# A change to a kernel

A Trainium2 kernel in raw Bass. Each change is traced through the code before it is run; then its result is given, and at the end why.

## The inputs

From the reference program:

~~~python
D_MODEL = 1024
BATCH = 1
SEQ = 512
DEPTH = 2
N_A = DEPTH // 2
N_B = DEPTH - N_A
EPS = 1e-6
D_FF = ((8 * D_MODEL + 3 * 256 - 1) // (3 * 256)) * 256
SSM_EXPAND = 2
D_INNER = SSM_EXPAND * D_MODEL
SSM_HEADDIM = 64
SSM_HEADS = D_INNER // SSM_HEADDIM
SSM_STATE = 128
SSM_GROUPS = 4
SSM_HPG = SSM_HEADS // SSM_GROUPS
CONV_W = 4
SSD_CHUNK = 256
D_XBC = D_INNER + 2 * SSM_GROUPS * SSM_STATE
D_SSM_IN = D_INNER + D_XBC + SSM_HEADS
NSA_HEADS = 16
NSA_KV_HEADS = 4
NSA_GROUP = NSA_HEADS // NSA_KV_HEADS
NSA_HEAD_DIM = 64
CMP_BLOCK = 32
CMP_STRIDE = 16
CMP_HIDDEN = 256
SEL_BLOCK = 64
N_SEL = 16
WINDOW = 512
Q_BLOCK = 128
N_BRANCH = 3
D_NSA_Q = NSA_HEADS * NSA_HEAD_DIM + NSA_HEADS * N_BRANCH
D_KV = 6 * NSA_KV_HEADS * NSA_HEAD_DIM
ROPE_THETA = 500000.0
ROT_DIMS = NSA_HEAD_DIM // 4
DEPTH_2 = 1
CHUNK = 64
GDN_HEADS = 4
GDN_HEAD_DIM = 128
GDN_WIDTH = GDN_HEADS * GDN_HEAD_DIM
GDN_CONV = 4
SB_HEADS = 8
SB_HEAD_DIM = 64
SB_WIDTH = SB_HEADS * SB_HEAD_DIM
def setup_inputs(seed=0):
    out = dict(first_inputs(seed))
    for name, value in second_inputs(seed + 1).items():
        if name != "x":
            out[name + "_2"] = value
    return out
def setup_inputs(seed=0):
    import zlib
    import numpy as np
    out = dict(_drawn_inputs(seed))
    spreads = {}
    factors = {'cmp_pos_k': 6.69,
     'norm_mix_pre_2': 4.022,
     'gdn_norm_w_2': 59.022,
     'norm_mix_post_2': 19.195,
     'norm_ffn_pre_2': 54.252,
     'norm_ffn_post_2': 103.796}
    for name, (base, spread) in spreads.items():
        noise = np.random.default_rng([zlib.crc32(name.encode()), seed]).standard_normal(out[name].shape)
        drawn = base * np.exp(spread * noise) if base else spread * noise
        out[name] = __import__('jax').numpy.asarray(drawn.astype(out[name].dtype))
    for name, factor in factors.items():
        out[name] = (out[name] * factor).astype(out[name].dtype)
    return out
~~~

## The kernel

This version passes the check below. Parts that the changes do not touch are left out, as marked.

~~~python
from contextlib import ExitStack, contextmanager
import numpy as np
import concourse.bass as bass
from concourse import mybir
ALU = mybir.AluOpType
ACT = mybir.ActivationFunctionType
AX = mybir.AxisListType
F32 = mybir.dt.float32
F32R = mybir.dt.float32r
BF16 = mybir.dt.bfloat16
P = 128
T = 512
D = 1024
KC = D // P
TT = T // P
EPS = 1e-6
D_FF, D_INNER, SSM_HEADS, SSM_GROUPS = 2816, 2048, 32, 4
XS_TILES = D_INNER // P
# ... lines 19 to 21 left out
SEG = [(0, 512), (512, 384), (896, 256), (1152, 128)]
NEG = -1e30
def swiglu_units(layer):
    w_in, w_out, groups = f"ffn_w_in.{layer}", f"ffn_w_out.{layer}", [(0, 8), (8, 8), (16, 6)]
    hidden = [[(w_in, 0, KC, c0 + (g0 + t) * P, P) for t in range(n) for c0 in (0, D_FF)] for g0, n in groups]
    outs = [[(w_out, g0, n, o * P, P) for o in range(KC)] for g0, n in groups]
    return hidden[0] + hidden[1] + outs[0] + hidden[2] + outs[1] + outs[2]
def relu2_units():
    hidden = [[("w_ff1_2.0", 0, KC, (8 * g + t) * P, P) for t in range(8)] for g in range(4)]
    outs = [[("w_ff2_2.0", 8 * g, 8, o * P, P) for o in range(KC)] for g in range(4)]
    return hidden[0] + hidden[1] + outs[0] + hidden[2] + outs[1] + hidden[3] + outs[2] + outs[3]
def unit_list():
    units, at = [], {}
    def part(name, more):
        at[name] = len(units)
# ... lines 37 to 63 left out
COLS = {}
def column_list():
    cols = [("c", 8), ("mod_b0", 48), ("kv_mod_b", 16), ("mod_b1", 48), ("conv_w", 4 * 24), ("conv_b", 24),
# ... lines 67 to 72 left out
    at = 0
    for name, w in cols:
        COLS[name] = (at, w)
        at += w
    return at
NCOLS = column_list()
# ... lines 79 to 84 left out
        self.eng, self.sem, self.n, self.more = eng, sem, 0, 0
# ... lines 86 to 94 left out
def loop(eng, count, links, per):
    with eng.Fori(0, count) as i:
        start = links.n if links else 0
        if links:
            links.more = i * per
        yield i
    if links:
        assert links.n - start == per, (links.n - start, per)
        links.n, links.more = start + count * per, 0
def build(nc, dram):
    units, at = unit_list()
    NU = len(units)
    with ExitStack() as ctx:
        def sem(name):
            return ctx.enter_context(nc.semaphore(name))
        def sbuf(name, width, dt=F32, scope=ctx, parts=P):
            return scope.enter_context(nc.sbuf_tensor(name, [parts, width], dt))
        def bank(name):
            return ctx.enter_context(nc.psum_tensor(name, [P, T], F32))
        cols = sbuf("cols", NCOLS)
# ... lines 115 to 127 left out
        h_hi = sbuf("h_hi", KC * T, F32R)
        h_lo = sbuf("h_lo", KC * T, F32R)
# ... lines 130 to 134 left out
        G = [G0, G1]
        B45, B4, B5 = two_banks("B45")
        B67, B6, B7 = two_banks("B67")
# ... lines 138 to 165 left out
        splits, k = {}, 0
# ... lines 167 to 171 left out
        outputs, k = {}, 0
# ... lines 173 to 181 left out
        def S(name):
            if name not in _s:
                _s[name] = sem(name)
            return _s[name]
        def load_unit(sp, i, j, wait=True):
# ... lines 187 to 189 left out
        def prep(act, u, i=0):
            s = u % SLOTS
            if u >= NU:
                return
            act.wait_ge(raw_ready[s], i * 16 + 16 * (u // SLOTS + 1))
            if u >= SLOTS:
                act.wait_ge(unit_done, i * SLOTS + u - SLOTS + 1)
            act.activation(w_hi[s][:, :], raw[s][:, :], ACT.Identity).then_inc(hi_done, 1)
# ... lines 198 to 203 left out
        def product(pe, u, hi, lo, i=0, out=None, m=P, blocks=range(KC), src=0, inc=True):
            s = u % SLOTS
            out = G[u % 2] if out is None else out
            pe.wait_ge(lo_done, i * SLOTS + u + 1)
            n = 0
            for k in blocks:
                c = slice((src + n) * T, (src + n + 1) * T)
                for q, (a, b) in enumerate(((w_hi, hi), (w_hi, lo), (w_lo, hi))):
                    ins = pe.matmul(out[0:m, :], a[s][:, k * P:k * P + m], b[:, c],
                                    start=(n == 0 and q == 0), stop=(n == len(blocks) - 1 and q == 2))
                n += 1
            if inc:
                ins.then_inc(unit_done, 1)
# ... lines 217 to 228 left out
        def unit_ready(eng, u, i=0):
            eng.wait_ge(unit_done, i * SLOTS + u + 1)
        def mod_load(act, g, i=0):
            g = i + g
            act.wait_ge(mod_used, g)
            act.dma_start(mod_w[:, :], dram["modw"][bass.ds(g * P, P), :]).then_inc(mod_ready, 16)
        def mod_first_load(act, g):
            act.dma_start(mod_first[g][:, :], dram["modw"][g * P:(g + 1) * P, :]).then_inc(mod_first_ready[g], 16)
# ... lines 237 to 252 left out
        def mod_sum(v, link, g, i=0):
            g = i + g
            src = mod_w[:, :]
            v.wait_ge(mod_ready, g * 16 - 112)
            v.wait_ge(mod_reduced, g)
            link(v.tensor_scalar(mod_acc[:, :], src[:, 0:MODW], csil[:, 0:1], None, ALU.mult))
            for k in range(1, KC):
                ins = v.scalar_tensor_tensor(mod_acc[:, :], src[:, k * MODW:(k + 1) * MODW], csil[:, k:k + 1],
                                             mod_acc[:, :], ALU.mult, ALU.add)
                if k < KC - 1:
                    link(ins)
            ins.then_inc(mod_used, 1)
        def mod_reduce(pe, g, i=0):
            g = i + g
            pe.wait_ge(mod_used, g + 1)
            for b in range(2):
                ins = pe.matmul(modp[:, bass.ds(g * 2 + b, 1)] if not isinstance(g, int) else modp[:, 2 * g + b:2 * g + b + 1],
                                mod_acc[:, b * P:(b + 1) * P], ones1, start=True, stop=True)
            ins.then_inc(mod_reduced, 1)
        def mod_bias(v, g0, n, count):
            v.wait_ge(mod_reduced, count)
            b0 = COLS["mod_b0"][0]
            v.tensor_tensor(mod[:, 2 * g0:2 * (g0 + n)], modp[:, 2 * g0:2 * (g0 + n)],
                            cols[:, b0 + 2 * g0:b0 + 2 * (g0 + n)], ALU.add).then_inc(mod_done, 1)
# ... lines 277 to 282 left out
        def stat_square(act, q, src):
            if q >= 2:
                act.wait_ge(sq_used, q - 1)
            act.activation(sq[:, (q % 2) * T:(q % 2 + 1) * T], src, ACT.Square).then_inc(sq_done, 1)
# ... lines 287 to 298 left out
        def inverse_root(act, n, width, free):
# ... lines 300 to 305 left out
            act.activation(NRM[:, :], diag[:, :], ACT.Exp, scale=-0.5).then_inc(rb_done, 1)
        def h_vector(v, n, k0, bcol, dst=None, late=None):
            hi, lo = dst or (h_hi, h_lo)
            v.wait_ge(rb_done, n + 1)
            for i in range(KC + 1):
# ... lines 311 to 317 left out
                if i:
# ... lines 319 to 321 left out
                    v.scalar_tensor_tensor(lo[:, j * T:(j + 1) * T], tn[:, (k % 2) * T:(k % 2 + 1) * T], bcol(j),
                                           hi[:, j * T:(j + 1) * T].bitcast(F32), ALU.add,
                                           ALU.subtract).then_inc(hl_done, 1)
# ... lines 325 to 340 left out
        def part_low(v, k, dst, i, hi=None):
            hi = u_hi[u_lo.index(dst)] if hi is None else hi
            v.wait_ge(hh_done, k + 1)
            v.tensor_tensor(dst[:, i * T:(i + 1) * T], tn[:, (k % 2) * T:(k % 2 + 1) * T],
                            hi[:, i * T:(i + 1) * T].bitcast(F32), ALU.subtract).then_inc(hl_done, 1)
        def add_output(v, u, count, dst, first, i=0):
            unit_ready(v, u, i)
            if first:
                v.tensor_copy(dst, G[u % 2][:, :]).then_inc(yo_done, 1)
            else:
                v.tensor_tensor(dst, dst, G[u % 2][:, :], ALU.add).then_inc(yo_done, 1)
# ... lines 352 to 360 left out
        def post_sum(v, name, o):
# ... lines 362 to 365 left out
            v.tensor_tensor(diag[:, :], diag[:, :], sq[:, (o % 2) * T:(o % 2 + 1) * T], ALU.add).then_inc(ysum_done, 1)
# ... lines 367 to 369 left out
        def residual_tensor(pe, name):
            p = posts[name]
            pe.wait_ge(ln_v_done, norms[name][0])
            for part, (src, ready, count) in enumerate(((diag[:, :], ysum_done, 6 * p + 6), (sq[:, T:2 * T], ysq_done, 8 * p + 8))):
                pe.wait_ge(ready, count)
                pe.matmul(STAT[:, :], onesf, src, start=(part == 0), stop=(part == 1)).then_inc(ystat_done, 1)
        def residual_vector(v, link, name, gate, nth):
            n, q0 = norms[name]
            gate_times_gain(v, link, name, gate, nth) if gate is not None else link(v.tensor_copy(amul[:, :], col(name, n=8)))
            v.wait_ge(rb_done, n + 1)
            for i in range(KC):
                c = slice(i * T, (i + 1) * T)
                link(v.scalar_tensor_tensor(y[:, c], y[:, c], amul[:, i:i + 1], NRM[:, :], ALU.mult, ALU.mult))
                v.tensor_tensor(x[:, c], x[:, c], y[:, c], ALU.add).then_inc(x_done, 1)
# ... lines 384 to 390 left out
        def ffn_steps(groups, per):
# ... lines 392 to 395 left out
            order.append(("O", len(groups) - 1))
            for kind, g in order:
                steps.append((kind, g, groups[g], u))
# ... lines 399 to 405 stand in the diff
                u1, m0 = u0 + du, mod_at(mods, hidden, outs)
                if kind == "H":
                    body = SLOTS // per
                    if outs:
                        pe.wait_ge(yo_done, y0 + outs)
                    def step(j, i=0, started=0):
                        for e in range(started, per):
# ... lines 413 to 416 left out
                            else:
                                pe.wait_ge(sa_done, i * body + sa0(k0) + hidden + j)
# ... lines 419 to 430 left out
                    else:
                        with loop(pe, n // body, None, 0) as i:
                            for j in range(body):
                                step(j, i)
                    hidden += n
                else:
                    pe.wait_ge(hl_done, k0 + sum(groups[:g + 1]))
                    pe.wait_ge(tn_done, k0 + hidden)
                    pe.wait_ge(sa_done, sa0(k0) + hidden + 1)
                    with loop(pe, 2, None, 0) as i:
# ... lines 441 to 448 stand in the diff
            for kind, g, n, du in ffn_steps(groups, per):
                u1, m0 = u0 + du, mod_at(mods, hidden, outs)
                if kind == "H":
                    body = SLOTS // per
                    with loop(act, n // body, None, 0) as i:
                        for j in range(body):
                            if mods is not None:
                                mod_load(act, m0 + j, i * body)
                            for e in range(per):
                                prep(act, u1 + j * per + e + 2, i)
                            k = k0 + hidden + j
                            unit_ready(act, u1 + j * per, i)
                            s = slice((k % 2) * T, (k % 2 + 1) * T)
                            act.activation(sq[:, s], G[(u1 + j * per) % 2][:, :],
                                           ACT.Silu if per == 2 else ACT.Relu).then_inc(sa_done, 1)
                            act.wait_ge(tn_done, i * body + k + 1)
                            act.activation(u_hi[g % 2][:, bass.ds(i * (body * T) + j * T, T)], tn[:, s],
                                           ACT.Identity).then_inc(hh_done, 1)
                    hidden += n
                else:
                    if g == len(groups) - 1:
                        for j in range(KC):
                            prep(act, u1 + j + 2)
                            if j >= 2:
                                post_square(act, name, j - 2, y0 + outs)
                        for j in range(KC - 2, KC):
                            post_square(act, name, j, y0 + outs)
# ... lines 476 to 484 stand in the diff
            for kind, g, n, du in ffn_steps(groups, per):
                u1, m0 = u0 + du, mod_at(mods, hidden, outs)
                if kind == "H":
                    body = SLOTS // per
                    with loop(v, n // body, link, 7 * body if mods is not None else 0) as i:
                        for j in range(body):
                            if mods is not None:
                                mod_sum(v, link, m0 + j, i * body)
                            k = k0 + hidden + j
                            s = slice((k % 2) * T, (k % 2 + 1) * T)
                            v.wait_ge(sa_done, i * body + sa0(k0) + hidden + j + 2)
                            v.wait_ge(hl_done, i * body + k - 1)
                            if per == 2:
                                unit_ready(v, u1 + j * per + 1, i)
                                v.tensor_tensor(tn[:, s], sq[:, s], G[(u1 + 1) % 2][:, :], ALU.mult).then_inc(tn_done, 1)
                            else:
                                v.tensor_tensor(tn[:, s], sq[:, s], sq[:, s], ALU.mult).then_inc(tn_done, 1)
                            v.wait_ge(hh_done, i * body + k + 1)
                            d = bass.ds(i * (body * T) + j * T, T)
                            v.tensor_tensor(u_lo[g % 2][:, d], tn[:, s], u_hi[g % 2][:, d].bitcast(F32),
                                            ALU.subtract).then_inc(hl_done, 1)
                    hidden += n
                elif g == len(groups) - 1:
                    for j in range(KC):
                        add_output(v, u1 + j, 0, y[:, j * T:(j + 1) * T], False)
                        if j >= 2:
# ... lines 511 to 520 stand in the diff
        u_hi, u_lo = [], []
        for i in range(2):
            u_hi.append(sbuf(f"u_hi{i}", KC * T, F32R, scope=ffn))
            u_lo.append(sbuf(f"u_lo{i}", KC * T, F32R, scope=ffn))
# ... lines 525 to 567 left out
        def rope_vector(v, link, src, turned, dst, fin):
            link(v.tensor_tensor(dst, src, rope[:, 0:T], ALU.mult))
            link(v.tensor_tensor(diag[:, :], turned, rope[:, T:2 * T], ALU.mult))
            v.tensor_tensor(dst, dst, diag[:, :], ALU.add).then_inc(fin, 1)
        def nsa_kv_tensor(pe):
            def aux(t):
# ... lines 574 to 576 left out
                src = sq[:, (t % 2) * T:(t % 2 + 1) * T]
                if t // 2 % 2 == 0:
                    pe.matmul((B4, B5)[t % 2][:, :], perm, src, start=True, stop=True).then_inc(aux_mm, 1)
# ... lines 580 to 634 left out
        def nsa_load(act):
            for name, dst in (("rope", rope), ("cw2", cw2)):
                act.dma_start(dst[:, :], dram[name]).then_inc(att_in, 16)
        def nsa_kv_scalar(act, link):
            act.dma_start(cw1[:, :], dram["cw1"][0:P, :]).then_inc(w1_ready, 16)
# ... lines 640 to 660 left out
            act.activation(gsig, G[ug % 2][0:48, :], ACT.Sigmoid).then_inc(gate_a, 1)
            for c in range(2):
                act.wait_ge(cmp_mm, c + 1)
                if c == 0:
                    act.dma_start(cw1[:, :], dram["cw1"][P:2 * P, :]).then_inc(w1_ready, 16)
                link(act.activation(hb[:, 0:2], B7[:, 0:2], ACT.Identity))
                for hh in range(2):
                    act.activation(hid[:, (2 * c + hh) * 124:(2 * c + hh + 1) * 124], B6[:, hh * 124:(hh + 1) * 124],
                                   ACT.Silu, bias=hb[:, hh:hh + 1]).then_inc(hid_done, 1)
        def nsa_kv_vector(v, link):
# ... lines 671 to 683 left out
            for t in range(4, 12):
# ... lines 685 to 689 left out
                else:
                    dst = vsel if t < 8 else vwin
                    v.tensor_copy(dst[:, :].rearrange("p (s c) -> p s c", s=TT)[:, :, (t % 2) * P:(t % 2 + 1) * P],
                                  (B4, B5)[t % 2][:, :].rearrange("p (s c) -> p s c", s=TT)).then_inc(kv_done, 1)
# ... lines 694 to 1274 left out
        def sb_scalar(act, link):
# ... lines 1276 to 1284 left out
            for n in range(9):
# ... lines 1286 to 1290 left out
                if n:
# ... lines 1292 to 1294 left out
                    act.activation(e, e, ACT.Exp).then_inc(ea_done, 1)
# ... lines 1296 to 1298 left out
        def heads_out(act, t):
            act.wait_ge(bo_mm, 2 * t + 2)
            act.activation(yb_hi[:, t * T:(t + 1) * T], G[0][:, :], ACT.Identity).then_inc(bo_hi, 1)
        def sb_vector(v, link):
            for t in range(8, 12):
                v.wait_ge(b_aux, t - 7)
                v.tensor_copy(s_vt[:, :].rearrange("p (s c) -> p s c", s=TT)[:, :, (t - 8) * P:(t - 7) * P],
                              (B4, B5)[t % 2][:, :].rearrange("p (s c) -> p s c", s=TT)).then_inc(bt_done, 1)
            def low(t):
                v.wait_ge(bo_hi, t + 1)
                v.tensor_tensor(yb_lo[:, t * T:(t + 1) * T], G[0][:, :], yb_hi[:, t * T:(t + 1) * T].bitcast(F32),
                                ALU.subtract).then_inc(bo_lo, 1)
# ... lines 1311 to 1360 left out
        def sc_scalar(act):
            k0 = splits["sc"]
            for t in range(4):
                for e in range(3):
                    prep(act, uC + 3 * t + e + 2)
                    if e == 0:
# ... lines 1367 to 1369 left out
                        act.activation(sq[:, (t % 2) * T:(t % 2 + 1) * T], G[(uC + 3 * t) % 2][:, :], ACT.Identity).then_inc(cx_done, 1)
                part_high(act, k0 + t, yc_hi, t)
        def sc_vector(v, link):
            k0 = splits["sc"]
            for t in range(4):
# ... lines 1375 to 1387 left out
                v.tensor_tensor(s, s, G[(uC + 3 * t + 2) % 2][:, :], ALU.mult).then_inc(tn_done, 1)
# ... lines 1389 to 1391 left out
        def mix_tensor(pe):
# ... lines 1393 to 1406 left out
            for o in range(KC):
                if o == 0:
                    pe.wait_ge(sg_done, 24)
                if o >= 2:
                    pe.wait_ge(yo_done, outputs["out2"] + o - 1)
                product(pe, uO2 + o, u_hi[0], u_lo[0])
        def mix_scalar(act):
            k0 = splits["mix2"]
            for o in range(KC):
                for b in range(3):
# ... lines 1417 to 1421 left out
                    act.activation(mod_w[:, b * T:(b + 1) * T], G[n % 2][:, :], ACT.Sigmoid).then_inc(sg_done, 1)
# ... lines 1423 to 1431 left out
        def mix_vector(v, link):
            k0 = splits["mix2"]
            for o in range(KC):
# ... lines 1435 to 1439 left out
                for b in range(3):
# ... lines 1441 to 1445 left out
                    if b == 1:
                        v.tensor_tensor(s, s, extra, ALU.add).then_inc(mg_done, 1)
                        v.wait_ge(mg_done, o + 1)
                v.tensor_tensor(s, s, extra, ALU.add).then_inc(tn_done, 1)
# ... lines 1450 to 1455 left out
        cbm = sbuf("cbm", SSM_GROUPS * 1280, scope=ssm)
        seg = sbuf("seg", 2 * 1280, scope=ssm)
        dtok = sbuf("dtok", TT * SSM_HEADS, scope=ssm)
        atok = sbuf("atok", TT * SSM_HEADS, scope=ssm)
        nega = sbuf("nega", 2 * KC * T - 7680 - 256, scope=ssm)
        ybuf = sbuf("ybuf", XS_TILES * T, scope=ssm)
        with ExitStack() as early:
            bc = sbuf("bc", 8 * T, scope=early)
        acsb = sbuf("acsb", 4 * T, scope=ssm)
        xss = sbuf("xss", 2 * T, scope=ssm)
        xdt = [sbuf(f"xdt{i}", T, scope=ssm) for i in range(2)]
        dts, cv, zs = seg[0:SSM_HEADS, 0:3 * T], tn, sq
        ssm.close()
        conv_done, cs_done, dt_v, dt_a, dt_t = S("conv_done"), S("cs_done"), S("dt_v"), S("dt_a"), S("dt_t")
        cb_mm, cb_done, acs_out, acs_in = S("cb_mm"), S("cb_done"), S("acs_out"), S("acs_in")
        seg_done, exp_done, m_done, zs_done = S("seg_done"), S("exp_done"), S("m_done"), S("zs_done")
        xt_mm, xdt_done, y_mm, y_done, y2_done = S("xt_mm"), S("xdt_done"), S("y_mm"), S("y_done"), S("y2_done")
        ub, ux = at["ssm_bc"], at["ssm_xz"]
        def conv(v, link, src, out, name, i0, taps, bias, fin, dyn=None):
            def w(k):
                a = COLS[name][0] + k
                if dyn is None:
                    return cols[:, a + taps * i0:a + taps * i0 + 1]
                return cols[:, bass.ds(dyn * taps + a, 1)]
            if bias is None:
                link(v.tensor_scalar(out, src, w(taps - 1), None, ALU.mult))
            else:
                link(v.tensor_scalar(out, src, w(taps - 1), bias, ALU.mult, ALU.add))
            for d in range(1, taps):
                ins = v.scalar_tensor_tensor(out[:, d:T], src[:, 0:T - d], w(taps - 1 - d), out[:, d:T],
                                             ALU.mult, ALU.add)
                if d < taps - 1:
                    link(ins)
            ins.then_inc(fin, 1)
        def ssm_tensor(pe):
            product_pair(pe, 0, h_hi, h_lo, 0, m=(SSM_HEADS, P))
            for t in range(8):
# ... lines 1493 to 1495 left out
                if u >= 3:
                    pe.wait_ge(conv_done, t - 1)
# ... lines 1498 to 1502 left out
            for n, src in enumerate((dts[:, T:2 * T], dts[:, 2 * T:3 * T])):
                for s in range(TT):
                    ins = pe.transpose(B4[:, n * P + s * 32:n * P + s * 32 + 32], src[:, s * P:(s + 1) * P],
# ... lines 1506 to 1508 left out
            for g in range(SSM_GROUPS):
                pe.wait_ge(cs_done, 5 + g)
                if g:
                    pe.wait_ge(cb_done, 4 * g)
                for s, (o, w) in enumerate(SEG):
                    dst = (B5, B6, B4, NRM)[s][:, 0:w]
# ... lines 1515 to 1531 stand in the diff
                pe.wait_ge(cb_done, 16)
                for s, (o, w) in enumerate(SEG):
                    for hh in range(2):
                        ins = pe.matmul(Y[j][64 * hh:64 * hh + 64, s * P:T],
                                        xdt[j][:, s * P + 64 * hh:s * P + 64 * hh + 64],
                                        seg[:, hh * 1280 + o:hh * 1280 + o + w],
                                        start=(s == 0), stop=(s == 3))
# ... lines 1539 to 1555 stand in the diff
            sums(1)
            sums(2)
            for o in range(2 * KC):
                g = o // KC
                pe.wait_ge(hl_done, splits["ssm"] + KC * (g + 1))
# ... lines 1561 to 1566 stand in the diff
            prep(act, 2)
            log_exp_tables(act)
            act.activation(nega[0:32, 0:1], col("a_log", parts=32), ACT.Exp).then_inc(dt_a, 1)
            act.wait_ge(dt_v, 2)
            act.activation(dts[:, T:2 * T], dts[:, T:2 * T], ACT.Exp, scale=-1.0).then_inc(dt_a, 1)
# ... lines 1572 to 1574 left out
            act.dma_start(dram["acs"], dts[:, 2 * T:3 * T]).then_inc(acs_out, 16)
            for t in range(8):
                prep(act, ub + t + 2)
                if t in (0, 4):
                    mod_load(act, 8 + t // 4)
                act.wait_ge(conv_done, t + 1)
# ... lines 1581 to 1604 stand in the diff
                n, q0 = norms[f"ssm{g}"]
                for k in range(4):
                    stat_square(act, q0 + k, ybuf[:, (4 * g + k) * T:(4 * g + k + 1) * T])
                stat_root(act, n, q0 + 4, 512, (tn_done, splits["ssm"] + 4 * g))
                if g >= 2:
                    prep(act, at["ssm_out"] + 2 * g - 2)
                for k in range(4 * g, 4 * g + 4):
# ... lines 1612 to 1619 stand in the diff
                post_square(act, "post_mix0", o, KC)
        def ssm_vector(v, link):
            unit_ready(v, 0)
            v.tensor_scalar(dts[:, 0:T], G[0][0:32, :], col("dt_bias", parts=32), None, ALU.add).then_inc(dt_v, 1)
# ... lines 1624 to 1628 left out
            v.scalar_tensor_tensor(dts[:, T:2 * T], dts[:, 0:T], 0.0, dts[:, T:2 * T], ALU.max, ALU.add).then_inc(dt_v, 1)
# ... lines 1630 to 1632 left out
            v.tensor_tensor_scan(dts[:, 2 * T:3 * T], const_row_ones, dts[:, 0:T], 0.0, ALU.mult, ALU.add).then_inc(dt_v, 1)
            for t in range(8):
                u = ub + t
                unit_ready(v, u)
                if t >= 2:
                    v.wait_ge(cs_done, t - 1)
# ... lines 1639 to 1643 left out
            v.tensor_copy(dtok[:, :], B4[:, 0:P]).then_inc(dt_v, 1)
            v.tensor_copy(atok[:, :], B4[:, P:2 * P]).then_inc(dt_v, 1)
            for g in range(SSM_GROUPS):
                for s, (o, w) in enumerate(SEG):
                    v.wait_ge(cb_mm, 4 * g + s + 1)
                    src = (B5, B6, B4, NRM)[s][:, 0:w]
                    a = g * 1280 + o
                    ins = v.tensor_tensor(cbm[:, a:a + P], src[:, 0:P], cst("tri"), ALU.mult)
                    if w > P:
                        ins = v.tensor_copy(cbm[:, a + P:a + w], src[:, P:w])
# ... lines 1654 to 1700 stand in the diff
                n, q0 = norms[f"ssm{g}"]
                if g == 2:
                    output(0)
                if g == 3:
                    output(2)
                v.wait_ge(rb_done, n + 1)
                for k in range(4 * g, 4 * g + 4):
                    kk = splits["ssm"] + k
                    full_ready(v, kk)
                    v.scalar_tensor_tensor(tn[:, (kk % 2) * T:(kk % 2 + 1) * T], ybuf[:, k * T:(k + 1) * T],
                                           col("ssm_norm", k), NRM[:, :], ALU.mult, ALU.mult).then_inc(tn_done, 1)
                    part_low(v, kk, u_lo[k // 8], k % 8)
                if g == 2:
# ... lines 1714 to 1719 stand in the diff
        block = ctx.enter_context(nc.Block())
        @block.sync
        def _(sp):
            sp.dma_start(cols[:, :], dram["cols"]).then_inc(cols_ready, 16)
            sp.dma_start(x[:, :].rearrange("p (k t) -> p k t", k=KC), dram["x"]).then_inc(x_loaded, 16)
            sp.dma_start(const[:, :], dram["const"]).then_inc(loaded, 16)
# ... lines 1726 to 1734 left out
            sp.dma_start(dram["out"], x[:, :]).then_inc(out_done, 16)
# ... lines 1736 to 1746 left out
        def _(act):
# ... lines 1748 to 1753 left out
            act.activation(csil[:, :], col("c", n=8), ACT.Silu).then_inc(S("c_done"), 1)
# ... lines 1755 to 1759 left out
            prep(act, 0)
            prep(act, 1)
            act.wait_ge(mod_done, 1)
            h_scalar(act, 0, modcol(0), 0)
# ... lines 1764 to 1770 stand in the diff
            nsa_kv_scalar(act, link)
            nsa_scalar(act, link)
            residual_scalar(act, "post_mix1", (ol_done, 8))
            pre_scalar(act, "pre_ffn1", resid["mix1"], splits["h_ffn1"], modcol(88))
            ffn_scalar(act, at["ffn1"], [8, 8, 6], 2, splits["ffn1"], outputs["ffn1"], "post_ffn1")
# ... lines 1776 to 1787 left out
        def _(v):
            link = Links(v, v_link)
            for ahead in (xdt_done, y_done, seg_done, y2_done):
                v.sem_inc(ahead, 1)
            v.wait_ge(cols_ready, 16)
            v.wait_ge(S("c_done"), 1)
            for g in range(8):
                mod_first_sum(v, link, g)
            mod_bias(v, 0, 8, 8)
# ... lines 1797 to 1809 stand in the diff
            nsa_vector(v, link)
            residual_vector(v, link, "post_mix1", 80, 3)
            one_plus_scale(v, link, "pre_ffn1", 96, 3)
            h_vector(v, norms["pre_ffn1"][0], splits["h_ffn1"], modcol(88))
            ffn_vector(v, link, at["ffn1"], [8, 8, 6], 2, splits["ffn1"], outputs["ffn1"], "post_ffn1")
            residual_vector(v, link, "post_ffn1", 104, 3)
# ... lines 1816 to 1828 left out
        def _(pe):
            pe.sem_inc(y_mm, 1)
# ... lines 1831 to 1833 left out
                    pe.wait_ge(loaded, 16)
                    stat_sums(pe, 0, 0, KC)
                mod_first_reduce(pe, g)
# ... lines 1837 to 1843 stand in the diff
            nsa_tensor(pe)
            residual_tensor(pe, "post_mix1")
            stat_sums(pe, *norms["pre_ffn1"], KC)
            ffn_tensor(pe, at["ffn1"], [8, 8, 6], 2, splits["ffn1"], outputs["ffn1"])
# ... lines 1848 to 1857 left out
def kernel(**inputs):
# ... lines 1859 to 1874 left out
    units, at = unit_list()
# ... lines 1876 to 1880 left out
    cols = np.zeros((P, NCOLS), np.float32)
# ... lines 1882 to 1952 left out
    dram = {n: nc.dram_tensor("in_" + n, a.shape, F32, kind="ExternalInput").ap() for n, a in arrays.items()}
    dram["acs"] = nc.dram_tensor("acs", (SSM_HEADS, T), F32, kind="Internal").ap()
    dram["out"] = nc.dram_tensor("out", (P, KC * T), F32, kind="ExternalOutput").ap()
# ... lines 1956 to 1958 left out
~~~

## The check

Each version is built for the chip and then run in the instruction-level simulator with its race detector on. The run must end, and the outputs must be finite and agree with the reference within bounds. A version can fail by a data race, a semaphore race, a deadlock, NaN or inf, wrong values, a read of memory that it has not written, or a refusal by the build. The simulator fills memory that was never written with NaN and refuses most reads of bytes that still belong to an earlier tile.

## Change 1, to the kernel above

~~~diff
--- before.py
+++ after.py
@@ -399,7 +399,9 @@
                 u += groups[g] * per if kind == "H" else KC
             return steps
         def mod_at(mods, hidden, outs):
-            return None if mods is None else mods + hidden + outs // 2
+            return None if mods is None else mods + hidden + outs
+        def output_mods(mods, g):
+            return 0 if mods is None or g > 1 else (4, 3)[g]
         def ffn_tensor(pe, u0, groups, per, k0, y0, mods=None):
             hidden = outs = 0
             for kind, g, n, du in ffn_steps(groups, per):
@@ -441,8 +443,8 @@
                         for j in range(4):
                             pe.wait_ge(yo_done, i * 4 + y0 + outs + j - 1)
                             product(pe, u1 + j, u_hi[g % 2], u_lo[g % 2], i, blocks=range(n))
-                            if mods is not None and g < 2 and j % 2:
-                                mod_reduce(pe, m0 + j // 2, i * 2)
+                            if j < output_mods(mods, g):
+                                mod_reduce(pe, m0 + j, i * output_mods(mods, g))
                     outs += KC
         def ffn_scalar(act, u0, groups, per, k0, y0, name, mods=None):
             hidden = outs = 0
@@ -476,9 +478,9 @@
                     else:
                         with loop(act, 2, None, 0) as i:
                             for j in range(4):
-                                if mods is not None and g < 2 and j % 2 == 0:
-                                    mod_load(act, m0 + j // 2, i * 2)
                                 prep(act, u1 + j + 2, i)
+                                if j < output_mods(mods, g):
+                                    mod_load(act, m0 + j, i * output_mods(mods, g))
                     outs += KC
         def ffn_vector(v, link, u0, groups, per, k0, y0, name, mods=None):
             hidden = outs = 0
@@ -511,10 +513,10 @@
                             post_sum(v, name, j - 1)
                     outs += KC
                 else:
-                    with loop(v, 2, link, 14 if mods is not None and g < 2 else 0) as i:
+                    with loop(v, 2, link, 7 * output_mods(mods, g)) as i:
                         for j in range(4):
-                            if mods is not None and g < 2 and j % 2:
-                                mod_sum(v, link, m0 + j // 2, i * 2)
+                            if j < output_mods(mods, g):
+                                mod_sum(v, link, m0 + j, i * output_mods(mods, g))
                             add_output(v, u1 + j, 0, y[:, bass.ds(i * (4 * T) + j * T, T)], g == 0, i)
                     outs += KC
         ffn = ctx.enter_context(ExitStack())
@@ -1515,17 +1517,16 @@
                     pe.matmul(dst, bc[:, g * T + s * P:g * T + (s + 1) * P],
                               bc[:, (4 + g) * T + s * P:(5 + g) * T], start=True, stop=True).then_inc(cb_mm, 1)
             Y = [B5, B6]
-            def pair(i, j, last=False):
-                t = i * 2 + j
+            def pair(t, i, j, last=False):
                 u = ux + 2 * j + 2
-                if not last:
-                    pe.wait_ge(conv_done, t + 9)
-                    product(pe, u, h_hi, h_lo, i)
                 pe.wait_ge(cs_done, t + 9)
                 pe.wait_ge(xdt_done, t + 1)
                 for s in range(TT):
                     ins = pe.transpose(B4[:, s * P:(s + 1) * P], xss[:, j * T + s * P:j * T + (s + 1) * P], ident)
                 ins.then_inc(xt_mm, 1)
+                if not last:
+                    pe.wait_ge(conv_done, t + 9)
+                    product(pe, u, h_hi, h_lo, i)
                 pe.wait_ge(xdt_done, t + 2)
                 pe.wait_ge(m_done, t * 2 + 2)
                 pe.wait_ge(y_done, t + 1)
@@ -1539,17 +1540,16 @@
                         if s == TT - 1:
                             ins.then_inc(y_mm, 1)
                 if not last:
-                    pe.wait_ge(zs_done, t + 2)
+                    pe.wait_ge(zs_done, t + 1)
                     product(pe, u + 1, h_hi, h_lo, i)
-                mod_reduce(pe, 10 + j, i * 2)
             pe.wait_ge(conv_done, 8)
             product(pe, ux, h_hi, h_lo)
             product(pe, ux + 1, h_hi, h_lo)
+            pair(0, 0, 0)
             with loop(pe, 7, None, 0) as i:
-                for j in range(2):
-                    pair(i, j)
-            pair(7, 0)
-            pair(7, 1, last=True)
+                pair(i * 2 + 1, i, 1)
+                pair(i * 2 + 2, i + 1, 0)
+            pair(15, 7, 1, last=True)
             def sums(g):
                 stat_sums(pe, *norms[f"ssm{g}"], 4)
             sums(0)
@@ -1561,6 +1561,8 @@
                 if o >= 2:
                     pe.wait_ge(yo_done, o - 1)
                 product(pe, at["ssm_out"] + o, u_hi[g], u_lo[g])
+                if 5 <= o < 15:
+                    mod_reduce(pe, 5 + o)
                 if o == 1:
                     sums(3)
         def ssm_scalar(act, link):
@@ -1581,24 +1583,38 @@
                 act.activation(bc[:, t * T:(t + 1) * T], cv[:, (t % 2) * T:(t % 2 + 1) * T], ACT.Silu).then_inc(cs_done, 1)
             act.wait_ge(acs_out, 16)
             act.wait_ge(cb_mm, 16)
-            with loop(act, 8, None, 0) as i:
-                for j in range(2):
-                    t = i * 2 + j
+            def acs_load(t, j):
+                act.dma_start(acsb[:, j * 2 * T:(j + 1) * 2 * T].rearrange("p (h t) -> p h t", h=2),
+                              dram["acs"][bass.ds(t * 2, 2), :].unsqueeze(0).to_broadcast([P, 2, T])).then_inc(acs_in, 16)
+            def xs_silu(t, j):
+                act.wait_ge(conv_done, t + 9)
+                act.wait_ge(y_done, t)
+                act.activation(xss[:, j * T:(j + 1) * T], cv[:, j * T:(j + 1) * T], ACT.Silu).then_inc(cs_done, 1)
+            def pair(t, i, j, more=True):
+                if more:
                     act.wait_ge(seg_done, t * 2 + 1)
-                    act.dma_start(acsb[:, j * 2 * T:(j + 1) * 2 * T].rearrange("p (h t) -> p h t", h=2),
-                                  dram["acs"][bass.ds(t * 2, 2), :].unsqueeze(0).to_broadcast([P, 2, T])).then_inc(acs_in, 16)
-                    mod_load(act, 10 + j, i * 2)
-                    prep(act, ux + 2 * j + 2, i)
-                    prep(act, ux + 2 * j + 3, i)
-                    act.wait_ge(conv_done, t + 9)
-                    act.wait_ge(y_done, t + 1)
-                    act.activation(xss[:, j * T:(j + 1) * T], cv[:, j * T:(j + 1) * T], ACT.Silu).then_inc(cs_done, 1)
-                    for hh in range(2):
-                        act.wait_ge(seg_done, t * 2 + hh + 2)
-                        sg = seg[:, hh * 1280:(hh + 1) * 1280]
-                        act.activation(sg, sg, ACT.Exp).then_inc(exp_done, 1)
-                    unit_ready(act, ux + 2 * j + 1, i)
-                    act.activation(zs[:, j * T:(j + 1) * T], G[(ux + 1) % 2][:, :], ACT.Silu).then_inc(zs_done, 1)
+                    acs_load(t + 1, 1 - j)
+                for hh in range(2):
+                    act.wait_ge(seg_done, t * 2 + hh + 2)
+                    sg = seg[:, hh * 1280:(hh + 1) * 1280]
+                    act.activation(sg, sg, ACT.Exp).then_inc(exp_done, 1)
+                if more:
+                    prep(act, ux + 2 * j + 4, i)
+                unit_ready(act, ux + 2 * j + 1, i)
+                act.activation(zs[:, j * T:(j + 1) * T], G[(ux + 1) % 2][:, :], ACT.Silu).then_inc(zs_done, 1)
+                if more:
+                    prep(act, ux + 2 * j + 5, i)
+                    xs_silu(t + 1, 1 - j)
+            acs_load(0, 0)
+            prep(act, ux + 2)
+            prep(act, ux + 3)
+            act.wait_ge(conv_done, 9)
+            act.activation(xss[:, 0:T], cv[:, 0:T], ACT.Silu).then_inc(cs_done, 1)
+            pair(0, 0, 0)
+            with loop(act, 7, None, 0) as i:
+                pair(i * 2 + 1, i, 1)
+                pair(i * 2 + 2, i + 1, 0)
+            pair(15, 7, 1, more=False)
             act.wait_ge(y2_done, XS_TILES + 1)
             log_exp_tables(act)
             for g in range(SSM_GROUPS):
@@ -1612,8 +1628,11 @@
                     part_high(act, splits["ssm"] + k, u_hi[k // 8], k % 8)
                 if g >= 2:
                     prep(act, at["ssm_out"] + 2 * g - 1)
+            mod_load(act, 10)
             for o in range(4, 2 * KC):
                 prep(act, at["ssm_out"] + o + 2)
+                if o < 13:
+                    mod_load(act, 7 + o)
                 if o >= KC + 2:
                     post_square(act, "post_mix0", o - KC - 2, KC)
             for o in range(KC - 2, KC):
@@ -1654,47 +1673,60 @@
                     ins.then_inc(cb_done, 1)
             v.wait_ge(dt_v, 8)
             v.wait_ge(cb_done, 16)
-            with loop(v, 8, link, 2 * (7 + 3)) as i:
-                for j in range(2):
-                    t = i * 2 + j
-                    unit_ready(v, ux + 2 * j, i)
-                    v.wait_ge(cs_done, t + 7)
-                    src = G[ux % 2][:, :]
-                    conv(v, link, src, cv[:, j * T:(j + 1) * T], "conv_w", 0, 4,
-                         cols[:, bass.ds(t + COLS["conv_b"][0], 1)], conv_done, dyn=t)
-                    v.wait_ge(acs_in, t * 16 + 16)
-                    for hh in range(2):
-                        v.wait_ge(y_mm, t * 2 + hh) if (j or hh) else v.wait_ge(y_mm, t * 2 + 1)
-                        for s, (o, w) in enumerate(SEG):
-                            ins = v.tensor_scalar(seg[:, hh * 1280 + o:hh * 1280 + o + w],
-                                                  acsb[:, j * 2 * T + hh * T + s * P:j * 2 * T + (hh + 1) * T],
-                                                  atok[:, bass.ds(t * 2 + (s * 32 + hh), 1)], 0.0,
-                                                  ALU.subtract, ALU.min)
-                        ins.then_inc(seg_done, 1)
-                    for hh in range(2):
-                        v.wait_ge(exp_done, t * 2 + hh + 1)
-                        sg = seg[:, hh * 1280:(hh + 1) * 1280]
-                        v.tensor_tensor(sg, sg, cbm[:, bass.ds((i // 2) * 1280, 1280)], ALU.mult).then_inc(m_done, 1)
-                    v.wait_ge(xt_mm, t + 1)
-                    if j:
-                        v.wait_ge(y_mm, t * 2 - 1)
-                    else:
-                        v.wait_ge(y_mm, t * 2 + 1)
-                    v.tensor_tensor(xdt[j][:, :].rearrange("p (s h d) -> p s h d", s=TT, h=2),
-                                    B4[:, :].rearrange("p (s h d) -> p s h d", s=TT, h=2),
-                                    dtok[:, :].rearrange("p (s h) -> p s h", s=TT)[:, :, bass.ds(t * 2, 2)]
-                                    .unsqueeze(3).to_broadcast([P, TT, 2, 64]), ALU.mult).then_inc(xdt_done, 1)
-                    mod_sum(v, link, 10 + j, i * 2)
-                    v.wait_ge(y_mm, t * 2 + 3)
-                    v.wait_ge(cs_done, t + 9)
-                    v.wait_ge(y2_done, t + 1)
-                    v.scalar_tensor_tensor(cv[:, j * T:(j + 1) * T], xss[:, j * T:(j + 1) * T],
-                                           cols[:, bass.ds(t + COLS["ssm_d"][0], 1)], (B5, B6)[j][:, :],
-                                           ALU.mult, ALU.add).then_inc(y_done, 1)
-                    v.wait_ge(y_done, t + 2)
-                    v.wait_ge(zs_done, t + 2)
-                    v.tensor_tensor(ybuf[:, bass.ds(t * T, T)], cv[:, j * T:(j + 1) * T], zs[:, j * T:(j + 1) * T],
-                                    ALU.mult).then_inc(y2_done, 1)
+            def front(t, i, j):
+                unit_ready(v, ux + 2 * j, i)
+                v.wait_ge(cs_done, t + 7)
+                conv(v, link, G[ux % 2][:, :], cv[:, j * T:(j + 1) * T], "conv_w", 0, 4,
+                     cols[:, bass.ds(t + COLS["conv_b"][0], 1)], conv_done, dyn=t)
+            def differences(t, j):
+                v.wait_ge(acs_in, t * 16 + 16)
+                v.wait_ge(y_mm, t * 2 + 1)
+                for hh in range(2):
+                    for s, (o, w) in enumerate(SEG):
+                        ins = v.tensor_scalar(seg[:, hh * 1280 + o:hh * 1280 + o + w],
+                                              acsb[:, j * 2 * T + hh * T + s * P:j * 2 * T + (hh + 1) * T],
+                                              atok[:, bass.ds(t * 2 + (s * 32 + hh), 1)], 0.0,
+                                              ALU.subtract, ALU.min)
+                    ins.then_inc(seg_done, 1)
+            def scaled(t, j):
+                v.wait_ge(xt_mm, t + 1)
+                v.tensor_tensor(xdt[j][:, :].rearrange("p (s h d) -> p s h d", s=TT, h=2),
+                                B4[:, :].rearrange("p (s h d) -> p s h d", s=TT, h=2),
+                                dtok[:, :].rearrange("p (s h) -> p s h", s=TT)[:, :, bass.ds(t * 2, 2)]
+                                .unsqueeze(3).to_broadcast([P, TT, 2, 64]), ALU.mult).then_inc(xdt_done, 1)
+            def masked(t, g):
+                for hh in range(2):
+                    v.wait_ge(exp_done, t * 2 + hh + 1)
+                    sg = seg[:, hh * 1280:(hh + 1) * 1280]
+                    v.tensor_tensor(sg, sg, cbm[:, bass.ds(g * 1280, 1280)], ALU.mult).then_inc(m_done, 1)
+            def finish(t, j):
+                v.wait_ge(y_mm, t * 2 + 3)
+                v.wait_ge(cs_done, t + 9)
+                v.wait_ge(y2_done, t + 1)
+                v.scalar_tensor_tensor(cv[:, j * T:(j + 1) * T], xss[:, j * T:(j + 1) * T],
+                                       cols[:, bass.ds(t + COLS["ssm_d"][0], 1)], (B5, B6)[j][:, :],
+                                       ALU.mult, ALU.add).then_inc(y_done, 1)
+                v.wait_ge(y_done, t + 2)
+                v.wait_ge(zs_done, t + 2)
+                v.tensor_tensor(ybuf[:, bass.ds(t * T, T)], cv[:, j * T:(j + 1) * T], zs[:, j * T:(j + 1) * T],
+                                ALU.mult).then_inc(y2_done, 1)
+            def pair(t, i, j, g, last=False):
+                differences(t, j)
+                finish(t - 1, 1 - j)
+                scaled(t, j)
+                masked(t, g)
+                if not last:
+                    front(t + 1, i + j, 1 - j)
+            front(0, 0, 0)
+            differences(0, 0)
+            scaled(0, 0)
+            masked(0, 0)
+            front(1, 0, 1)
+            with loop(v, 7, link, 2 * 3) as i:
+                pair(i * 2 + 1, i, 1, i // 2)
+                pair(i * 2 + 2, i + 1, 0, (i + 1) // 2)
+            pair(15, 7, 1, 3, last=True)
+            finish(15, 1)
             def output(o):
                 add_output(v, at["ssm_out"] + o, o, y[:, (o % KC) * T:(o % KC + 1) * T], o < KC)
             for g in range(SSM_GROUPS):
@@ -1714,6 +1746,8 @@
                     output(1)
             for o in range(3, 2 * KC):
                 output(o)
+                if o < 13:
+                    mod_sum(v, link, 7 + o)
                 if o >= KC + 2:
                     post_sum(v, "post_mix0", o - KC - 1)
         const_row_ones = cst("onesf", parts=32, w=1).to_broadcast([32, T])
@@ -1764,7 +1798,7 @@
             ssm_scalar(act, link)
             residual_scalar(act, "post_mix0", (tn_done, splits["h_ffn0"]))
             pre_scalar(act, "pre_ffn0", resid["mix0"], splits["h_ffn0"], modcol(24))
-            ffn_scalar(act, at["ffn0"], [8, 8, 6], 2, splits["ffn0"], outputs["ffn0"], "post_ffn0", 26)
+            ffn_scalar(act, at["ffn0"], [8, 8, 6], 2, splits["ffn0"], outputs["ffn0"], "post_ffn0", 20)
             nsa_load(act)
             residual_scalar(act, "post_ffn0", (tn_done, splits["h_kv"]))
             pre_scalar(act, "pre_mix1", resid["ffn0"], splits["h_kv"], modcol(48))
@@ -1797,13 +1831,13 @@
             one_plus_scale(v, link, "pre_mix0", 8, 1)
             h_vector(v, 0, 0, modcol(0))
             ssm_vector(v, link)
-            mod_bias(v, 8, 16, 26)
+            mod_bias(v, 8, 12, 20)
             residual_vector(v, link, "post_mix0", 16, 2)
             one_plus_scale(v, link, "pre_ffn0", 32, 2)
             h_vector(v, norms["pre_ffn0"][0], splits["h_ffn0"], modcol(24))
-            ffn_vector(v, link, at["ffn0"], [8, 8, 6], 2, splits["ffn0"], outputs["ffn0"], "post_ffn0", 26)
-            mod_bias(v, 24, 32, 56)
-            residual_vector(v, link, "post_ffn0", 40, 2)
+            ffn_vector(v, link, at["ffn0"], [8, 8, 6], 2, splits["ffn0"], outputs["ffn0"], "post_ffn0", 20)
+            mod_bias(v, 20, 36, 56)
+            residual_vector(v, link, "post_ffn0", 40, 3)
             one_plus_scale(v, link, "kv_norm", 56, 3)
             h_vector(v, norms["pre_mix1"][0], splits["h_kv"], modcol(48))
             nsa_kv_vector(v, link)
@@ -1837,7 +1871,7 @@
             ssm_tensor(pe)
             residual_tensor(pe, "post_mix0")
             stat_sums(pe, *norms["pre_ffn0"], KC)
-            ffn_tensor(pe, at["ffn0"], [8, 8, 6], 2, splits["ffn0"], outputs["ffn0"], 26)
+            ffn_tensor(pe, at["ffn0"], [8, 8, 6], 2, splits["ffn0"], outputs["ffn0"], 20)
             residual_tensor(pe, "post_ffn0")
             stat_sums(pe, *norms["pre_mix1"], KC)
             nsa_kv_tensor(pe)
~~~

### Trace

1. Hunks in order.
 - `mod_at` uses `outs` instead of `outs // 2`; `output_mods` gives 4 then 3 per half of an O step.
 - `ffn_tensor`, `ffn_scalar`, `ffn_vector`: `mod_reduce`, `mod_load`, `mod_sum` move to j below that number; the link count becomes `7 * output_mods`.
 - `ssm_tensor` pair: transposes (B4) go ahead of the product; the `zs_done` wait falls from t+2 to t+1; peeled to 0, 7×2, 15; `mod_reduce` moves to the output units.
 - `ssm_scalar`: `acs_load`, `xs_silu` are skewed by one tile; mod loads move.
 - `ssm_vector`: front, differences, scaled, masked, finish are skewed; the `y_mm` waits change.
 - Callers: 26 becomes 20, `mod_bias` ranges change, and `residual_vector` "post_ffn0" gets nth 3.

2. Mod group count. SSM groups: 8 and 9 in the bc loop; PE `5 <= o < 15` gives 10..19; vector o 3..12 gives 10..19; scalar has 10, then o 4..12 giving 11..19. FFN0 starts at 20. With steps H8, H8, O0, H6, O1, O2: H gives 20..27 and 28..35. O0 has m0 = 20+16+0 = 36. If `output_mods` is 4, i*4+j gives 36..43. H6 has m0 = 20+16+8 = 44, giving 44..49. O1 has m0 = 20+22+8 = 50, three per half: 50..52 and 53..55. The total is 56, matching `mod_bias(v, 20, 36, 56)`. Before: 26+16 = 42, O0 42..45, H6 46..51, O1 52..55. All agree.

3. Link counts. `mod_sum` links the first instruction and k=1..6, so 7. In O loops, 7*4 = 28 and 7*3 = 21 per trip. O2 has g=2, so 0 and no sums. In the SSM loop each of two pairs calls one front: conv links its first and d=1,2, so 3. That gives 6 = 2*3. `residual_vector` and `mod_bias` link nothing new.

4. Bias readiness. `mod_bias(v, 8, 12, 20)` fills mod columns 16..39. `post_mix0` gate 16 spans 16..23, scale 32..39, shift 24..31. All lie in 16..39. `post_ffn0` gate 40 needs columns 40..47, from the third bias; nth 3 waits for it. With nth meaning a `mod_done` count, biases number 1, 2, 3. Closed.

5. Mod pipeline in the SSM tail. Scalar `mod_load` 10 waits `mod_used` ≥ 10, from the sum of 9 in the bc phase. Vector o=3 does output(3), then sum 10. Load 11 at scalar o=4 after `prep(at+6)`, waiting `mod_used` 11. Prep of unit 6 needs `unit_done` of an earlier slot. SLOTS is 4 if FFN `body = SLOTS // per` is 2 with loops dividing 8 and 6 (and ux + 4 per trip of two pairs): unit 6 waits for unit 2. Vector sum 11 at o=4 follows output(4), needing product 4, prepared before. PE reduces 10 at o=5, after product 5; it needs sum 10 (vector o=3). Vector sum 11 needs `mod_reduced` ≥ 11, from PE after product 5. Product 5 waits `yo_done` 4, met by output(3) (count 4). The vector then performs output(4), yo 5, and waits for PE product 5, whose unit 5 was prepared before `mod_load(10)`. At o=n, sum 7+n needs reduce 6+n, at PE o=n+1; product n+1 needs `yo_done` n, available. Prep of unit n+1 occurs at scalar o=n-1, before load 6+n; that prep precedes. Scalar o=n-1 itself requires earlier loads: load 6+n-1 waits sum 5+n, vector o=n-2. No cycle. The last: reduce 19 at o=14, sum 19 at o=12. Good.

6. FFN O loop. Scalar: prep u1+j+2, then load m0+j, waiting sum m0+j-1 at vector j-1. Vector j: sum m0+j, needing reduce m0+j-1 from PE j-1, then `add_output` j. PE j waits `yo_done` y0+outs+j-1 (i=0), so outputs through j-2, then product j, then reduce j, needing sum j. Vector sum j runs before `add_output` j. No cycle. For O0 the preceding H ends with reduce m0-1. In O1 the j=3 trip has none, and i=1 starts with 53; indices continue. `mod_ready` at g*16-112 has one increment per load, each load held by `mod_used` g, so ordered.

7. SSM scalar/vector/PE skew: does any cycle stall? Initials are one ahead: `xdt_done`, `y_done`, `seg_done`, `y2_done` and `y_mm` each start at 1. Tile 0:
 - Scalar: `acs_load(0,0)`, preps ux+2 and ux+3, `conv_done` 9, silu giving `cs_done` 9.
 - Vector front(0): unit ux, `cs_done` 7, conv giving 9. differences(0): `acs_in` 16, `y_mm` 1, `seg_done` 3.
 - PE pair 0: `cs_done` 9, `xdt_done` 1, transposes, `xt_mm` 1; then `conv_done` 9, product ux+2.
 - Vector scaled(0): `xdt_done` 2. Scalar pair(0): `seg_done` 1, `acs_load` 1, exp at `seg_done` 2 and 3. masked(0): `m_done` 2. front(1): unit ux+2, `cs_done` 8, conv into cv half 1, `conv_done` 10.
 - Scalar prep ux+4 waits unit ux done; zs needs ux+1 done. prep ux+5, xs_silu(1): `conv_done` 10, `y_done` 1.
 - PE: y matmuls wait `xdt_done` 2, `m_done` 2, `y_done` 1; then `zs_done` 1, product ux+3.
 Does `zs_done` start at 0? The old wait t+2 at PE pair t, with zs(t) issued by scalar, and finish's `zs_done` t+2 retained.

8. Is the `zs_done` base 0 or 1? The advance list is `(xdt_done, y_done, seg_done, y2_done)`, without `zs_done`; lines 1748 to 1753 are unseen. The old scalar incremented once per tile, and old finish of tile 15 waited 17 with 16 increments, so a further increment existed (likely scalar's own advance). Hence base 1: zs(t) gives t+2. New PE t+1 then means zs(t-1) done. Product u+1 = ux+2j+3 writes G[(ux+1)%2], which zs(t) reads after ux+2t+1. So product ux+2t+3 overwrites the bank zs(t) reads, under a wait covering only zs(t-1), if base is 1.

9. Is there another ordering? PE before that product: `lo_done` of unit ux+3. For tile 0 that prep precedes zs(0) on scalar, so it orders nothing. For tile t≥1, unit ux+2t+3 is prepared as ux+2*j+5 in pair t-1 (j the previous parity), after zs(t-1), before zs(t). `m_done` t*2+2 follows exp, before zs(t). So none covers zs(t). The base must be settled: under base 0 the old passing program's final `v.wait_ge(zs_done, 17)` could never be met, since the old loop makes 16 increments and no later zs exists. Unless an unseen bc-phase line increments it once; either way the base is 1.

10. Real conflict at t=0: PE waits `zs_done` ≥ 1, already true, and starts product ux+3 into G[(ux+1)%2] after the y matmuls. Scalar's zs(0) follows exp(0), `prep(act, ux+4)`, then ACTIVATE. `m_done` 2 comes after both exps, so PE's y matmuls start about when scalar is in prep. Nothing orders zs(0)'s read before the PE write. Old code waited t+2, exactly this. The Trainium skill's PSUM page says two engines on one bank and quadrant collide unless a semaphore guards them. Could a slot dependency help? Unit ux+3 weights were ready earlier; no.

11. Remaining places. xss half at xs_silu(t+1) waits `y_done` t+1's predecessor value t+1-... = y(t-1) with base 1: xs_silu(n) waits n, so finish(n-2) done; matching half. cv conv(t+1) follows finish(t-1) on vector; the y2 read of cv precedes on the same queue. seg overwrite: differences(t) waits `y_mm` 2t+1, both heads of t-1. xdt[j] reuse is covered by that same wait. B4 transposes(t) wait `xdt_done` t+1, scaled(t-1). Y[j] at t waits `y_done` t+1, finish(t-1). acsb half for t+1 waits `seg_done` 2t+1, differences(t-1). These close.

12. Forecast: the lowered `zs_done` wait leaves the PE write of G[(ux+1)%2] unordered with scalar's Silu read. No deadlock appears earlier, and the race detector should report this at the first tile.

Verdict before the run: it fails with a data race (chance of passing: 14 in 100).

### Result

The version failed with a semaphore race.

~~~text
SemaphoreRace: Activation (I-293) increments semaphore 221:acs_in from 16 to 32 and is not ordered after DVE (I-3923)'s wait for it >= 16, which can be met by Activation (I-283) (incremented it to 16) and also by this update: on hardware the wait may pass after either.
~~~

## Trying a fix

The message names two Activation loads: I-283 takes `acs_in` from 0 to 16 and I-293 to 32. DVE's I-3923 is `differences(0, 0)` waiting for 16. `acs_load(1, 1)` waits only for `seg_done` 1, the initial count, so neither that DVE wait nor the first load's completion precedes it. Packets of two DMAs may mix their increments. In general `seg_done` 2t+1 proves only `differences(t-1)`: acsb reuse is safe, the count is not. The skewed `acs_load(t + 1, 1 - j)` set this off. Waiting for `acs_in` 16t+16 on Activation orders the increments and still lets the load precede `differences(t)`. Steps 8 to 10 also hold: `zs_done` t+1 proves only zs(t-1), while product ux+2t+3 overwrites zs(t)'s bank; t+2 is needed.

~~~diff
--- before.py
+++ after.py
@@ -1541,5 +1541,5 @@
                             ins.then_inc(y_mm, 1)
                 if not last:
-                    pe.wait_ge(zs_done, t + 1)
+                    pe.wait_ge(zs_done, t + 2)
                     product(pe, u + 1, h_hi, h_lo, i)
             pe.wait_ge(conv_done, 8)
@@ -1594,4 +1594,5 @@
                 if more:
                     act.wait_ge(seg_done, t * 2 + 1)
+                    act.wait_ge(acs_in, t * 16 + 16)
                     acs_load(t + 1, 1 - j)
                 for hh in range(2):
~~~

Each load's increments now follow all those of the load before, and the kept `seg_done` wait protects its acsb half. PE writes the gate bank only after zs(t). Neither wait closes a cycle: load t was already issued, and zs(t) needs only unit ux+2t+1 from the previous PE pair and exponentials that precede it. Counts of links and increments stay unchanged. The main risk is a hidden fault in the moved modulation work or in left-out aliases. Chance of passing: 83 in 100.

The patched version failed with a data race.

~~~text
RaceCondition: Single-core race (core 0)
WRITE(tn) without proper synchronization with prior op READ(tn) which is DVE instruction #195, but this WRITE is only synchronized with DVE instructions through #194.
Prior Instruction I-4049 : DVE TensorTensor out=[dt.float32@ybuf_set:R[DVE_tmp_4054][[8192, 128], [1, 512]]] in=[dt.float32@tn_set:[[1024, 128], [1, 512]], dt.float32@sq_set:[[1024, 128], [1, 512]]] op=AluOpType.mult  update:S[y2_done]++1
[cut]
~~~

### A second try, on top of the first

The `acs_in` race is gone; another fault that it hid now shows. The cut message does not print the later writer. I-4049, read #195, is `finish`'s product into ybuf, reading tn, which is cv, at half 0, and raising `y2_done`. The printed code's next writer of that half is `conv` in `front(t + 1, i + j, 1 - j)`, with j = 1, after `finish(t - 1, 1 - j)`. The `y_done` wait inside `finish` covers only its first instruction, likely #194. The product of tile t-1 takes `y2_done` to t+1, yet `finish(t-1)` waits only for t. The old loop put another tile's `finish`, with its `y2_done` wait, between the two. A wait for t+1 before `front` restores this; tile order stays.

~~~diff
--- before.py
+++ after.py
@@ -1718,4 +1718,5 @@
                 masked(t, g)
                 if not last:
+                    v.wait_ge(y2_done, t + 1)
                     front(t + 1, i + j, 1 - j)
             front(0, 0, 0)
~~~

The convolution may overwrite its cv half only after `finish(t-1)` has read it. Its increment is already queued earlier on DVE, so the wait cannot deadlock. It also precedes `differences(t+1)`, and so covers zs(t+1) overwriting the sq half that this product read. The other printed reuses, of seg, xdt, xss and B4, pass through another engine's count. A race in a left-out alias or in the moved tail work remains possible. Chance of passing: 85 in 100.

The patched version passed the check.

The pass confirms that both reported races are gone; the patched version was not run on a chip. The `zs_done` line was never tested alone. The three waits cure their faults and keep the skew. Activation now starts load t+1 only after load t has landed, so two loads no longer overlap. The preset of 1 on `zs_done` stands in left-out lines; steps 8 and 9 infer it from the old loop's last wait. The first forecast's "needs only" is false: `prep(act, ux + 2 * j + 4, i)` also stands before zs(t).

## Why change 1 failed

An increment that a wait for at least a count did not count, and that could help to meet it in place of those it did count, must be ordered after that wait, or after the increments which it did count. Before the change, load t+1 waited for `seg_done` 2t+3, the end of `differences(t)`, and so followed that tile's wait on `acs_in`. The skewed guard ends one tile earlier.

The second fault has its own rule. Where one DVE instruction reads bytes and a later one overwrites them, the race detector asks for a wait or an explicit drain that covers the read's completion, a wait through its own increment or one ordered after it. The count of an earlier instruction is not enough, and neither is queue position.

A chip can be harmed by the first fault. The Trainium skill's DMA page says two DMAs in flight sharing a semaphore can fill the count with a mix of engine completions. The vector could then read parts of `acsb` that had not landed. That harm was not run. Whether a chip would be harmed by the second fault was not run either; the evidence for it is the detector's report.

The trace in hindsight. Step 7 failed. It wrote "`acs_in` 16", then "`seg_done` 1, `acs_load` 1", and never asked whether the second load could add to `acs_in` before the first wait passed. Step 11 checked `acsb` only as a buffer, through `seg_done` 2t+1. The preset of 1 listed in step 7, set beside `act.wait_ge(seg_done, t * 2 + 1)`, already showed load 1 unordered.

Steps 8 to 10 named a further fault, the `zs_done` wait lowered to t+1. The patched version has t+2 again. Neither message reports that fault, and it was not run in isolation. Step 12 and the verdict forecast a data race on it at the first tile; the first report was the semaphore race on `acs_in`, which no step named.

Step 11 also closed the reuse of `cv` with "on the same queue". That took queue position for completion, and the first patched run reported exactly this read of `tn`. The last instruction of `finish` raises `y2_done`, so step 11 had to look for a wait on that count before `front(t + 1, ...)`, and there was none.

Step 5 has a slip that does not change its result. It wrote "load 6+n-1 waits sum 5+n", but load 5+n waits for `mod_used` 5+n, which is sum 4+n at vector o=n-3.

To carry over. When a change prefetches a DMA one tile earlier on a semaphore already in use, put the presets into the guard before the new load. Check that the load follows the consumer's wait for the previous load or that load's completion, as well as the last read of the buffer being overwritten. When the skew moves work within one engine, look again, before each overwrite, for a wait or an explicit drain that covers the last reader's completion, directly or through another engine.
